# A change to a kernel

A Trainium2 kernel in raw Bass. Each change is traced through the code before it is run; then its result is given, and at the end why.

## The inputs

From the reference program:

~~~python
D_MODEL = 1024
BATCH = 1
SEQ = 256
DEPTH = 1
F32 = jnp.float32
RMS_EPS = 1e-6
N_ATTN_HEADS = 8
ATTN_HEAD_DIM = 64
ATTN_W = N_ATTN_HEADS * ATTN_HEAD_DIM
IDX_HEADS = 16
IDX_DIM = 32
IDX_Q = IDX_HEADS * IDX_DIM
TOPK_MAX = 256
Q_BLOCK = 64
N_BUCKETS = 32
MAX_DISTANCE = 128
RWKV_HEADS = 8
RWKV_HEAD = 64
RWKV_W = RWKV_HEADS * RWKV_HEAD
DECAY_LORA = 64
ICLR_LORA = 64
GATE_LORA = 128
RWKV_IN = 3 * RWKV_W + DECAY_LORA + ICLR_LORA + GATE_LORA
GN_EPS = 64e-5
RWKV_START = 3 * ATTN_W + IDX_Q + IDX_DIM + IDX_HEADS
N_IN = RWKV_START + RWKV_IN + 2 * D_MODEL
IN_SPLITS = (ATTN_W, 2 * ATTN_W, 3 * ATTN_W, 3 * ATTN_W + IDX_Q,
             3 * ATTN_W + IDX_Q + IDX_DIM, RWKV_START,
             RWKV_START + RWKV_IN, RWKV_START + RWKV_IN + D_MODEL)
RWKV_SPLITS = (RWKV_W, 2 * RWKV_W, 3 * RWKV_W, 3 * RWKV_W + DECAY_LORA,
               3 * RWKV_W + DECAY_LORA + ICLR_LORA)
N_EXPERTS = 64
N_GROUPS = 8
TOPK_GROUPS = 4
MOE_TOPK = 8
EXPERT_FF = 256
def setup_inputs(seed=0):
    out = dict(first_inputs(seed))
    for name, value in second_inputs(seed + 1).items():
        if name != "x":
            out[name + "_2"] = value
    return out
def setup_inputs(seed=0):
    import zlib
    import numpy as np
    out = dict(_drawn_inputs(seed))
    spreads = {}
    factors = {'k_k': 5.738,
     'k_a': 5.149,
     'lnx_g': 5.054,
     'lnx_b': 5.701,
     'ev_norm_2': 2.919,
     'diff_lq1_2': 8.0,
     'diff_subln_2': 5.138,
     'mla_g_cq_2': 8.0,
     'mla_g_ckv_2': 8.0,
     'od_norm_2': 6.136,
     'xa_norm_2': 8.0,
     'xa_mem_norm_2': 8.0,
     'final_norm_2': 2.819}
    for name, (base, spread) in spreads.items():
        noise = np.random.default_rng([zlib.crc32(name.encode()), seed]).standard_normal(out[name].shape)
        drawn = base * np.exp(spread * noise) if base else spread * noise
        out[name] = jnp.asarray(drawn.astype(out[name].dtype))
    for name, factor in factors.items():
        out[name] = (out[name] * factor).astype(out[name].dtype)
    return out
~~~

## The kernel

This version passes the check below. Parts that the changes do not touch are left out, as marked.

~~~python
import math
from contextlib import ExitStack
import numpy as np
import concourse.bass as bass
from concourse import mybir
F32 = mybir.dt.float32
FR = mybir.dt.float32r
I32 = mybir.dt.int32
ACT = mybir.ActivationFunctionType
ALU = mybir.AluOpType
AX = mybir.AxisListType
P = 128
S = 256
TT = S // P
D = 1024
DC = D // P
# ... lines 17 to 23 left out
NE = 64
FF = 256
EC = FF // P
CAP = 64
FIXED, WHOLE, TWINS, NOVF = 8, 32, 12, (S * 8) // (CAP + 1)
NBLK = FIXED + WHOLE + TWINS + NOVF
GRP = 8
# ... lines 31 to 44 left out
    _at += _rows
NCOL = _at
LAMBDA_INIT = 0.8 - 0.6 * math.exp(0.0)
def block_order():
    order = [("fixed", e) for e in range(FIXED)]
    whole, twin, more, loaded = 0, 0, 0, 0
# ... lines 51 to 57 stand in the diff
            order.append(("twin", WHOLE + 2 * twin))
            twin, loaded = twin + 1, loaded + 2
        else:
            order.append(("whole", whole))
            whole, loaded = whole + 1, loaded + 1
    return order
BLOCKS = block_order()
def first_rows():
    rows, n = [], 0
    for kind, i in BLOCKS:
        rows.append(CAP * (NBLK - NOVF + i) if kind == "more" else CAP * n)
        n += kind != "more"
    return rows
FIRST_ROW = first_rows()
def shape_constants():
# ... lines 73 to 93 left out
    tab = np.zeros((4, 2 * NBLK), np.float32)
    for n, (kind, i) in enumerate(BLOCKS):
        for half in range(2):
            at = 2 * n + half
            tab[0, at] = {"fixed": -(i + 1), "whole": i + 1, "twin": i + 1 + half, "more": MORE + i + 1}[kind]
            tab[1, at] = 0.0 if kind == "twin" else -32.0 * half - (CAP * i if kind == "more" else 0)
            if kind == "twin":
                tab[2, at] = FIRST_ROW[n] + 32 * half
            elif kind != "more" and half == 0:
                tab[2, at] = FIRST_ROW[n]
    tab[3, 0:4] = 0.5 + CAP * np.arange(4)
    tab = np.broadcast_to(tab, (P,) + tab.shape).copy()
    tab[:, 3, 4], tab[:, 3, 5] = t + 0.5, t + 1.0
    out["c_blocks"] = tab.reshape(P, -1)[:, 0:6 * NBLK + 6]
# ... lines 108 to 122 left out
class Stage:
# ... lines 124 to 140 left out
    def sbuf(self, name, shape, dtype=F32):
        return self.ctx.enter_context(self.nc.sbuf_tensor(f"{self.name}_{name}", shape, dtype))
    def sem(self, name):
        sem = self.ctx.enter_context(self.nc.semaphore(f"{self.name}_{name}"))
# ... lines 145 to 156 left out
class Weights:
    def __init__(self, nc, ctx):
        self.slots = ctx.enter_context(nc.sbuf_tensor("weight_ring", [P, RING, SLOT], F32))
        self.landed = [ctx.enter_context(nc.semaphore(f"weights_landed_{i}")) for i in range(RING)]
        self.filled = ctx.enter_context(nc.semaphore("banks_filled"))
# ... lines 162 to 168 left out
        self.held = self.expert = None
# ... lines 170 to 179 left out
    def load(self, sp, n):
        _, source, chunks, cols = self.items[n]
        if n >= RING:
            sp.wait_ge(self.filled, self.done_at[n - RING])
        dst = self.slots[:, n % RING, 0:chunks * cols].rearrange("p (c n) -> p c n", c=chunks)
        if isinstance(source, tuple):
# ... lines 186 to 189 left out
            if self.held != at:
                self.held = at
                self.expert = sp.value_load(self.chosen[0:1, at:at + 1], min_val=0, max_val=NE - 1)
            src = table[bass.DynSlice(self.expert, 1)].rearrange("o a n -> (o a) n").rearrange(how, p=P)
# ... lines 194 to 196 left out
class Hybrid:
# ... lines 198 to 208 left out
    def plan_weights(self):
# ... lines 210 to 237 left out
        wide("moe", "sh_gate", d["sh_gate"][0], False, 0, FF)
        wide("moe", "sh_up", d["sh_up"][0], False, 0, FF)
        wide("moe", "sh_down", d["sh_down"][0], True, 0, D)
        def expert(s, h, name, how, chunks, cols):
            kind, i = BLOCKS[s]
            if kind == "more":
                return
# ... lines 245 to 258 stand in the diff
        for j in range(6):
            early_kv("moe", j)
        early_kv("ev_norm", 6)
        ev = d["ev_w_in_2"][0]
        wide("ev_in", "ev_in", ev, False, 0, 1984)
        early_kv("mlan", 7)
# ... lines 265 to 298 left out
    def products(self, name, units):
# ... lines 300 to 307 left out
        whole = {u["item"] for u in units if u.get("operand") is not operand or operand is None}
        first_split = max(max(whole, default=-1) + 1, 1)
        if len(items) - first_split < 2:
            first_split = len(items)
        with Stage(nc, name) as st:
            filled, base = w.filled, w.n_filled
# ... lines 314 to 317 left out
            for i, u in enumerate(units):
                n[u["engine"]] += 1
                u["order"] = n[u["engine"]]
# ... lines 321 to 333 left out
            def splits(eng, who):
                at = [first_split]
                def upto(item):
                    while at[0] <= min(item, len(items) - 1):
                        i, k = at[0], at[0] - first_split
                        if who == "act":
                            w.arrived(eng, items[i])
                            if k >= 2:
                                eng.wait_ge(filled, done[i - 2])
# ... lines 343 to 349 left out
            with nc.Block() as block:
                self.weight_loads(block, name)
                @block.tensor
                def _(pe):
                    for i, u in enumerate(units):
                        if i >= BANKS:
                            old = units[i - BANKS]
                            pe.wait_ge(drained[old["engine"]], old["order"])
# ... lines 358 to 372 left out
                        mm.then_inc(filled, 1)
                def drains(eng, who):
# ... lines 375 to 385 left out
                    for i, u in enumerate(units):
                        upto(u["item"] + 1)
                        if u["engine"] == who:
                            eng.wait_ge(filled, base + i + 1)
                            if u["order"] > 1:
                                eng.wait_ge(drained[who], u["order"] - 1)
# ... lines 392 to 398 left out
    def start(self):
        nc, d, w, ps = self.nc, self.dram, self.w, self.psum
# ... lines 401 to 421 left out
        with Stage(nc, "start") as st:
# ... lines 423 to 429 left out
            (silu, repeated, x_turned, rows_turned, rows_copied, half_sum, summed, rooted, diag_made, spread, m4_made, cols_turned, cols_made,
# ... lines 431 to 433 left out
            later = [
                (self.wsmall[0:DH, 0:512], d["decay_up"][0]),
                (self.wsmall[DH:P, 512:1024], d["iclr_up"][0]),
                (self.wsmall[:, 1024:1536], d["gate_up"][0]),
# ... lines 438 to 448 left out
            with nc.Block() as block:
                self.weight_loads(block, "mod1")
                @block.scalar
                def _(act):
# ... lines 453 to 458 left out
                    nc.scalar.activation(c1[:], c1[:], ACT.Silu).then_inc(silu, 1)
# ... lines 460 to 480 left out
                def _(pe):
# ... lines 482 to 498 left out
                    for v in range(2):
                        for half in range(2):
                            j = 2 * v + half
                            for c in range(DC):
                                mm = nc.tensor.matmul(ps[half * DH:(half + 1) * DH, 6, v * DC + c:v * DC + c + 1],
# ... lines 504 to 509 left out
                def _(dve):
# ... lines 511 to 513 left out
                    dve.wait_ge(silu, 1)
# ... lines 515 to 531 left out
                    dve.wait_ge(w.filled, base + DC)
# ... lines 533 to 545 left out
    def matvec(self, pe, key, bank, k):
# ... lines 547 to 557 left out
        mm.then_inc(w.filled, 1)
# ... lines 559 to 566 left out
    def norm(self, name, x, dst, gain_dram, modulate=None, out_dram=None, tokens=None, normed=None):
        nc = self.nc
        with Stage(nc, name) as st:
# ... lines 570 to 573 left out
            landed, stored = st.sem("gain_landed"), st.sem("stored")
            half_sum, summed, rooted, ready, turned = (st.sem(s) for s in ("half_summed", "summed", "rooted", "ready", "turned"))
            drained, steps = {"act": st.sem("drained_by_act"), "dve": st.sem("drained_by_dve")}, st.sem("dve_steps")
            with nc.Block() as block:
# ... lines 578 to 585 left out
                def _(act):
# ... lines 587 to 591 left out
                    if out_dram is not None:
                        for t in range(TT):
                            act.wait_ge(ready, t + 1)
                            act.dma_start(out_dram[:, t, :], y[:, t, :]).then_inc(stored, 16)
                        act.wait_ge(stored, 16 * TT)
# ... lines 597 to 634 left out
        nc, ps = self.nc, self.psum
# ... lines 636 to 681 left out
    def norm_twice(self, loads, early):
        nc, ps, d = self.nc, self.psum, self.dram
        x, dst = self.x, self.hT
        with Stage(nc, "ev_norm") as st:
# ... lines 686 to 694 left out
            with nc.Block() as block:
# ... lines 696 to 708 left out
                def _(act):
# ... lines 710 to 726 left out
                    for t in range(TT):
                        nc.scalar.activation(x[:, t, :], y[:, t, :], ACT.Copy, scale=stat[:, 4 + t:5 + t]).then_inc(scaled, 1)
                    self.memory_unit_out(act, 6, 7, unit_at, unit_made)
                    act.wait_ge(unit_made, 1)
                    act.wait_ge(scaled, TT)
# ... lines 732 to 805 left out
    def rwkv(self):
        nc = self.nc
        with ExitStack() as keep, ExitStack() as projected:
# ... lines 809 to 812 left out
            def T(name, shape):
                return keep.enter_context(nc.sbuf_tensor("rw_" + name, shape, F32))
            SC = [P, 4, S]
            gate, bonus, A, R, V, yT = (T(n, SC) for n in ("gate", "bonus", "A", "R", "V", "yT"))
# ... lines 817 to 826 left out
    def rwkv_prepare(self, z, gate, bonus, A, B, K, R, V, pend):
        nc, col = self.nc, self.column
        SC = [P, 4, S]
        with Stage(nc, "rwprep") as st:
# ... lines 831 to 840 left out
            with nc.Block() as block:
# ... lines 842 to 920 left out
                def _(act):
# ... lines 922 to 949 left out
                    act.wait_ge(w.filled, base + DC)
                    a.activation(self.mod_rows[:, 0, :], self.psum[:, 0, :], ACT.Copy).then_inc(rows_copied, 1)
                    act.wait_ge(w.filled, base + 2 * DC)
                    a.activation(self.mod_rows[:, 1, :], self.psum[:, 1, :], ACT.Copy).then_inc(rows_copied, 1)
                    act.wait_ge(rows_copied, 2)
    def rwkv_chunks(self, head, B, K, V, BK, pend, gate, bonus, yT):
        nc = self.nc
        W = QH * DH
        with Stage(nc, "rwchunk") as st:
# ... lines 959 to 963 left out
            filled, act_done, steps = st.sem("filled"), st.sem("act_done"), st.sem("dve_steps")
# ... lines 965 to 973 left out
            with nc.Block() as block:
                self.weight_loads(block, "rwchunk1")
                @block.tensor
                def _(pe):
                    def scores(j):
# ... lines 979 to 990 left out
                        mm.then_inc(filled, 1)
                    def tokens(n):
# ... lines 993 to 998 left out
                        mm.then_inc(filled, 1)
# ... lines 1000 to 1010 left out
                def _(act):
                    def copy(dst, src, at):
                        act.wait_ge(filled, at)
# ... lines 1014 to 1019 left out
                def _(dve):
                    for j, at in ((1, 3), (2, 5), (3, 8)):
                        dve.wait_ge(filled, at)
# ... lines 1023 to 1194 left out
        self.g2 = self.keep("gate_2", [P, D], self.layer, "right")
# ... lines 1196 to 1263 left out
    def attend(self, name, units, scale, ns=1, neg_lam=None):
        nc, ps = self.nc, self.psum
        n = len(units)
        with Stage(nc, name) as st:
# ... lines 1268 to 1271 left out
            scored, maxed, exped, normed, turned, copied, valued, stored = (st.sem(x) for x in (
                "scored", "maxed", "exped", "normed", "turned", "copied", "valued", "stored"))
            steps = st.sem("dve_steps")
            with nc.Block() as block:
                self.weight_loads(block, name)
                @block.tensor
                def _(pe):
                    for i in range(-1, n + 2):
# ... lines 1280 to 1297 left out
                        if i >= 2:
                            u = i - 2
                            pe.wait_ge(copied, u + 1)
                            if u >= 2:
                                pe.wait_ge(stored, u - 1)
# ... lines 1303 to 1307 left out
                def _(dve):
                    v, ch = nc.vector, Chain(dve, steps)
                    for i in range(n + 2):
# ... lines 1311 to 1336 left out
                        if i >= 2:
# ... lines 1338 to 1340 left out
                            v.tensor_copy(dst, src).then_inc(stored, 1)
                    dve.wait_ge(stored, n)
# ... lines 1343 to 1361 left out
    def sparse_attention(self):
        nc, ps = self.nc, self.psum
# ... lines 1364 to 1366 left out
        with Stage(nc, "dsa_keep") as keep:
            bias = keep.sbuf("bias", [P, QH, TT, S])
            with Stage(nc, "dsa") as st:
# ... lines 1370 to 1374 left out
                vals, vout, stored, landed = st.sem("bias_values"), st.sem("bias_out"), st.sem("stored"), st.sem("landed")
# ... lines 1376 to 1382 left out
                with nc.Block() as block:
                    self.weight_loads(block, "dsa")
                    @block.tensor
                    def _(pe):
# ... lines 1387 to 1399 left out
                        for g, (name, i, _) in enumerate(gates):
# ... lines 1401 to 1407 left out
                            mm.then_inc(w.filled, 1)
                    @block.scalar
                    def _(act):
                        act.wait_ge(vout, 1)
                        act.dma_start(rows, brow[:]).then_inc(stored, 16)
                        act.wait_ge(stored, 16)
# ... lines 1414 to 1417 left out
                        for g, (_, i, dst) in enumerate(gates):
                            act.wait_ge(w.filled, base + g + 1)
# ... lines 1420 to 1463 left out
    def mix_and_project(self):
        nc = self.nc
        units = []
        with Stage(nc, "mixtmp") as st:
            tmp = st.sbuf("tmp", [P, 512])
            for src, gate, key in ((self.attnT, self.ga, "w_attn_br"), (self.rwT, self.gr, "w_rwkv_br")):
                for i in range(2):
                    for j in range(2):
                        m = 4 * i + 2 * j
                        def drain(eng, bank, chain, m=m, gate=gate, key=key):
                            b = bank.rearrange("p (c s) -> p c s", c=2)
                            t = tmp[:].rearrange("p (c s) -> p c s", c=2)
                            if key == "w_attn_br":
                                return nc.vector.tensor_tensor(self.hT[:, m:m + 2, :], b, gate[:, m:m + 2, :], ALU.mult)
                            chain.step(nc.vector.tensor_tensor(t, b, gate[:, m:m + 2, :], ALU.mult))
# ... lines 1479 to 1483 left out
        self.residual("out", "w_out", self.hT, DC, 0, gate=self.mod_row(0))
    def residual(self, name, key, srcT, nk, c0, gate=None):
        nc = self.nc
        with Stage(nc, name + "tmp") as st:
            tmp = st.sbuf("tmp", [P, TT, 256])
            units = []
            for i in range(4):
                u = self.to_tokens((key, i), srcT, nk, 0, 256, None, "dve")
                def drain(eng, bank, chain, i=i):
                    b = bank.rearrange("p (t n) -> p t n", t=TT)
                    x = self.x[:, :, i * 256:(i + 1) * 256]
                    if gate is None:
                        return nc.vector.tensor_tensor(x, x, b, ALU.add)
                    g = gate[:, i * 256:(i + 1) * 256].unsqueeze(1).to_broadcast([P, TT, 256])
# ... lines 1498 to 1502 left out
    def moe(self):
        nc, ps, w, d = self.nc, self.psum, self.w, self.dram
        NG, EG = 8, NE // 8
        K = self.keep
        self.memT, self.mkT, self.mv = K("memory_T", [P, DC, S]), K("memory_keys_T", [P, DC, S]), K("memory_values", [P, TT, D])
        with Stage(nc, "moe") as st:
# ... lines 1509 to 1520 left out
            NGRP, COLS = -(-NBLK // GRP), 2 * NBLK
# ... lines 1522 to 1524 left out
            order, cols, over = st.sbuf("order_key", [NE, NE]), st.sbuf("expert_columns", [NE, 12]), st.sbuf("over", [NE, NE])
# ... lines 1526 to 1529 left out
            key = st.sbuf("place_in_block", [P, TT, 2 * GRP * NGRP])
# ... lines 1531 to 1535 left out
            onehot = st.sbuf("onehot", [P, 2, TT, GRP * CAP], FR)
            xg = st.sbuf("block_tokens_T", [P, 2, DC, GRP * CAP])
            gu = st.sbuf("gate_up", [P, 2, FF])
            silu, hid = st.sbuf("silu", [P, 2, EC, CAP]), st.sbuf("hidden", [P, 2, EC, CAP])
            ob = st.sbuf("block_out", [P, 3, 512])
            acc = st.sbuf("expert_sum", [P, TT, D])
            rows = nc.dram_tensor("expert_rows", [NBLK * CAP, D], F32).ap()
            (steps, mask_made, placed, blocks_landed, place_read, place_turned, more_made, start_found, owner_made, key_found,
             key_made, edges_made, edges_spread, edge_made, chosen_made, xh_made, xl_made, sh_silu,
             sh_hidden, acc_made, onehot_made, gathered, xg_made, gu_made, turned, silu_made, hid_made, ob_made, row_made,
             added) = (st.sem(x) for x in (
# ... lines 1547 to 1550 left out
                 "gate_up_made", "gate_up_turned", "silu_made", "hidden_made", "block_out_made", "row_index_made", "row_added"))
            further_in_landed, further_out_landed, spare_cleared = (st.sem(x) for x in (
                "further_gate_up_landed", "further_down_landed", "spare_cleared"))
            mgain, mstat = st.sbuf("memory_gain", [P, DC]), st.sbuf("memory_stat", [P, 8])
            (mem_landed, mem_summed, mem_rooted, mem_diag, mem_spread, mem_turned, mem_made, kv_made) = (st.sem(x) for x in (
                "memory_landed", "memory_summed", "memory_rooted", "memory_diagonal_made", "memory_factors_spread", "memory_turned",
                "memory_made", "memory_kv_made"))
            stored = [st.sem(f"block_out_{i}_stored") for i in range(3)]
            fetched = self.fetched
# ... lines 1560 to 1572 stand in the diff
            for s in range(NBLK):
                for h in range(self.experts_in(s) if BLOCKS[s][0] != "more" else 0):
                    w.done_at[w.index[("exp_gate", s, h)]] = w.done_at[w.index[("exp_up", s, h)]] = up_at[s]
                    w.done_at[w.index[("exp_down", s, h)]] = down_at[s]
            kv_at = w.n_filled
            for j in range(6):
# ... lines 1579 to 1581 left out
            EDGE, PICK = GRP - 1, (9, 10, 11, 12, 13, 19, 21, 22)
            SPREAD, TURN = 2 * GRP + GRP - 1, [GRP * g + GRP - 1 for g in (3, 4, 5, 6)]
# ... lines 1584 to 1586 left out
            sh_s, sh_h = ob[:, 0, :].rearrange("p (c s) -> p c s", c=EC), ob[:, 1, :].rearrange("p (c s) -> p c s", c=EC)
            spare = {"exp_gate": self.mkT[:], "exp_up": self.mv[:].rearrange("p t (c n) -> p (t c) n", n=FF),
                     "exp_down": self.hT[:].rearrange("p (c k) n -> p c (k n)", c=EC)}
            def weights_of(name, s, h):
                return spare[name] if BLOCKS[s][0] == "more" else w.view((name, s, h))
            def arrived(pe, name, s, h):
                if BLOCKS[s][0] == "more":
                    pe.wait_ge(further_out_landed if name == "exp_down" else further_in_landed,
                               (16 if name == "exp_down" else 32) * (BLOCKS[s][1] + 1))
                else:
                    w.arrived(pe, (name, s, h))
            def turned_gate_up(s):
                return ps[:, 2 + s % 2 * 5, 0:S].rearrange("p (c n) -> p c n", c=EC)
            def chunks_in(i):
                r = i % GRP
                if i // GRP + 1 >= NGRP:
# ... lines 1603 to 1609 stand in the diff
                def _(pe):
                    for j, name in enumerate(("sh_gate", "sh_up")):
                        w.arrived(pe, (name, 0))
                        wv = w.view((name, 0))
                        for m in range(EC):
# ... lines 1615 to 1617 left out
                        mm.then_inc(w.filled, 1)
# ... lines 1619 to 1630 left out
                    for t in range(TT):
                        for k in range(EC):
                            for half in range(2):
                                mm = nc.tensor.matmul(ps[:, 3 + 2 * t + half, :], sh_h[:, k, t * P:(t + 1) * P],
                                                      wv[:, k, half * 512:(half + 1) * 512], start=(k == 0), stop=(k == EC - 1))
                    mm.then_inc(w.filled, 1)
                    def gather(g, c):
                        n = DC * g + c
                        if n >= 2:
                            pe.wait_ge(xg_made, n - 1)
                            if c == 0 and GRP * (g - 1) - 1 in TURN:
                                pe.wait_ge(mem_made, TURN.index(GRP * (g - 1) - 1) + 2)
                            elif c == 0 and GRP * (g - 1) - 1 == SPREAD:
                                pe.wait_ge(mem_made, 1)
                            elif c == 0 and GRP * (g - 1) - 1 == EDGE:
# ... lines 1646 to 1655 left out
                    def up(s):
                        n = self.experts_in(s)
                        for h in range(n):
                            arrived(pe, "exp_gate", s, h)
                            arrived(pe, "exp_up", s, h)
                        if s >= 2:
                            pe.wait_ge(gu_made, s - 1)
                        else:
                            pe.wait_ge(sh_hidden, 1)
                        if s % GRP == 0:
                            pe.wait_ge(xg_made, DC * (s // GRP + 1))
                        slots, c0 = CAP // n, s % GRP * CAP
                        for k in range(DC):
                            for j, name in enumerate(("exp_gate", "exp_up")):
                                for h in range(n):
                                    o = j * CAP + h * slots
                                    mm = nc.tensor.matmul(ps[o:o + slots, s % 2, 0:FF],
                                                          xg[:, s // GRP % 2, k, c0 + h * slots:c0 + (h + 1) * slots],
                                                          weights_of(name, s, h)[:, k, :], start=(k == 0), stop=(k == DC - 1),
                                                          skip_group_check=n > 1)
                        mm.then_inc(w.filled, 1)
                    def turn(s):
                        pe.wait_ge(gu_made, s + 1)
                        if s >= 2:
                            pe.wait_ge(hid_made, s - 1)
                        elif s == 1:
                            pe.wait_ge(key_made, 1)
                        for c in range(EC):
                            mm = nc.tensor.transpose(ps[:, 2 + s % 2 * 5, c * P:(c + 1) * P], gu[:, s % 2, bass.DynSlice(c, P, EC)], self.ident[:, :])
                        mm.then_inc(turned, 1)
                    def down(s):
                        n = self.experts_in(s)
                        for h in range(n):
                            arrived(pe, "exp_down", s, h)
                        pe.wait_ge(hid_made, s + 1)
                        if s >= 2:
                            pe.wait_ge(ob_made, s - 1)
                        slots = CAP // n
                        for k in range(EC):
                            for half in range(2):
                                for h in range(n):
                                    o = half * CAP + h * slots
                                    mm = nc.tensor.matmul(ps[o:o + slots, 5 + s % 2, :], hid[:, s % 2, k, h * slots:(h + 1) * slots],
                                                          weights_of("exp_down", s, h)[:, k, half * 512:(half + 1) * 512],
                                                          start=(k == 0), stop=(k == EC - 1), skip_group_check=n > 1)
                        mm.then_inc(w.filled, 1)
# ... lines 1702 to 1710 left out
                    up(0)
                    pe.wait_ge(owner_made, 1)
                    for t in range(TT):
                        found = ps[:, 7, t * COLS:(t + 1) * COLS]
                        nc.tensor.matmul(found, posT[:, t * P:(t + 1) * P], own[:, :], start=True, stop=False)
# ... lines 1716 to 1726 stand in the diff
                            pe.wait_ge(edges_made, 3)
                            pe.wait_ge(xg_made, DC * (i // GRP + 2))
                            nc.tensor.matmul(ps[:, 3, 0:3 * NE], ones[0:NE, :], posT[:, 0:3 * NE], start=True,
                                             stop=True).then_inc(edges_spread, 1)
                        elif i == SPREAD:
                            pe.wait_ge(mem_diag, TT)
                            pe.wait_ge(xg_made, DC * (i // GRP + 2))
                            nc.tensor.matmul(ps[:, 3, 0:S], ones, mdiag.rearrange("p t q -> p (t q)"), start=True,
                                             stop=True).then_inc(mem_spread, 1)
                        elif i in TURN:
                            pe.wait_ge(xg_made, DC * (i // GRP + 2))
                            for j in range(2):
                                for t in range(TT):
                                    o = j * S + t * P
# ... lines 1741 to 1748 stand in the diff
                @block.scalar
                def _(act):
                    def gathered_out(g, c):
                        act.wait_ge(gathered, DC * g + c + 1)
                        nc.scalar.activation(xg[:, g % 2, c, :], ps[:, 3 + c % 2, :], ACT.Copy).then_inc(xg_made, 1)
                    def gate_up(s):
                        act.wait_ge(w.filled, up_at[s])
                        if s >= 2:
                            act.wait_ge(turned, s - 1)
                        nc.scalar.activation(gu[:, s % 2, :], ps[:, s % 2, 0:FF], ACT.Copy).then_inc(gu_made, 1)
                    def gate(s):
                        act.wait_ge(turned, s + 1)
                        if s >= 2:
                            act.wait_ge(hid_made, s - 1)
                        nc.scalar.activation(silu[:, s % 2], turned_gate_up(s)[:, :, 0:CAP], ACT.Silu).then_inc(silu_made, 1)
                    def further(m, names):
                        if m == NOVF:
                            return
                        at = 2 * BLOCKS.index(("more", m))
                        e = act.value_load(chosen[0:1, at:at + 1], min_val=0, max_val=NE - 1)
                        used = act.value_load(chosen[0:1, COLS + at:COLS + at + 1], min_val=0, max_val=1)
                        for name in names:
                            act.dma_start(spare[name], d[name][0][bass.DynSlice(e, 1)].rearrange("o a n -> (o a) n").rearrange(
                                "(p c) n -> p c n", p=P), cond=used).then_inc(
                                    further_out_landed if name == "exp_down" else further_in_landed, 16)
                    def store(s):
                        act.wait_ge(ob_made, s + 1)
                        for half in range(2):
                            act.dma_start(rows[FIRST_ROW[s]:FIRST_ROW[s] + CAP, half * 512:(half + 1) * 512],
                                          ob[half * CAP:(half + 1) * CAP, s % 3, :]).then_inc(stored[s % 3], 16)
# ... lines 1779 to 1781 left out
                    act.wait_ge(w.filled, base + 1)
                    nc.scalar.activation(sh_s, ps[:, 0, :].rearrange("p (c s) -> p c s", c=EC), ACT.Silu).then_inc(sh_silu, 1)
                    act.wait_ge(w.filled, base + 3)
                    for t in range(TT):
                        for half in range(2):
                            nc.scalar.activation(acc[:, t, half * 512:(half + 1) * 512], ps[:, 3 + 2 * t + half, :],
                                                 ACT.Copy).then_inc(acc_made, 1)
# ... lines 1789 to 1812 stand in the diff
                        elif i == 18:
                            act.wait_ge(mem_summed, 1)
                            nc.scalar.activation(mstat[:, 2:4], mstat[:, 0:2], ACT.Sqrt).then_inc(mem_rooted, 1)
                    for j in range(6):
                        self.memory_unit_out(act, j, KV_BANKS[j], kv_at + j + 1, kv_made)
                    act.wait_ge(kv_made, 6)
                @block.vector
                def _(dve):
# ... lines 1821 to 1848 left out
                    dve.wait_ge(w.filled, base + 2)
                    v.tensor_tensor(sh_h, ps[:, 1, :].rearrange("p (c s) -> p c s", c=EC), sh_s, ALU.mult).then_inc(sh_hidden, 1)
                    def onehots(g, places, n):
                        for t in range(TT):
                            v.tensor_tensor(onehot[:, g % 2, t, :].rearrange("p (s n) -> p s n", n=n),
                                            places[:, t, :].unsqueeze(2).to_broadcast([P, GRP * CAP // n, n]),
                                            count[:, 0:n].unsqueeze(1).to_broadcast([P, GRP * CAP // n, n]),
# ... lines 1856 to 1861 left out
                    v.scalar_tensor_tensor(out=order[:], in0=ps[0:NE, 7, 2 * NE:3 * NE], scalar=float(CAP), in1=count[0:NE, :],
                                           op0=ALU.mult, op1=ALU.subtract).then_inc(place_read, 1)
                    dve.wait_ge(place_read, 1)
                    onehots(0, pos[:, :, 0:GRP], CAP)
                    ch.step(v.memset(order[:, 0:FIXED], -BIG))
                    ch.step(v.scalar_tensor_tensor(out=order_of, in0=tokens_of, scalar=float(CAP), in1=tab[3][0:NE, 4:5],
                                                   op0=ALU.mult, op1=ALU.subtract))
                    ch.step(v.tensor_scalar(over[:], order[:], order_of, None, ALU.is_gt))
# ... lines 1870 to 1872 left out
                    ch.step(v.tensor_scalar(slots_of, place_of, WHOLE + 0.5, CAP / 2, ALU.is_lt, ALU.mult))
                    ch.step(v.tensor_scalar(slots_of, slots_of, CAP / 2, None, ALU.add))
# ... lines 1875 to 1883 left out
                    ch.step(v.scalar_tensor_tensor(out=shift_of, in0=start_of, scalar=float(CAP), in1=slots_of, op0=ALU.mult, op1=ALU.subtract))
# ... lines 1885 to 1897 left out
                    onehots(1, key[:, :, 2 * GRP:4 * GRP], CAP // 2)
# ... lines 1899 to 1908 left out
                    def row_edges():
                        ch.step(v.tensor_tensor_reduce(out=ownm[:], in0=own[:], in1=tab[2][0:NE, :], scale=1.0, scalar=0.0,
                                                       op0=ALU.mult, op1=ALU.add, accum_out=row_of))
                        ch.step(v.scalar_tensor_tensor(out=further_row_of, in0=shift_of, scalar=float(CAP * (NBLK - NOVF)), in1=row_of,
# ... lines 1913 to 1918 left out
                        ch.step(v.tensor_tensor(addr[:], addr[:], wide(2), ALU.mult))
                        ch.step(v.tensor_tensor(addr[:], addr[:], wide(1), ALU.add))
                        ch.step(v.tensor_tensor(addr[:], addr[:], pos[:], ALU.add))
                    def pick(k):
                        for src, dst in ((addr, rowf), (sel, share)):
# ... lines 1924 to 1945 stand in the diff
                        if i == 1:
                            shares()
                        elif i == 2:
                            ranks()
                        elif i == 3:
                            row_edges()
                        elif i == EDGE:
# ... lines 1953 to 1955 left out
                        elif i == EDGE + 1:
                            addresses()
                        elif i in PICK:
                            pick(PICK.index(i))
                        elif i == SPREAD + 1:
                            v.tensor_scalar(row[:], rowf[:], -1.0, None, ALU.add).then_inc(row_made, 1)
                        elif i in (14, 15):
                            t = i - 14
                            dve.wait_ge(acc_made, 4)
                            ch.step(v.tensor_tensor(acc[:, t, :], acc[:, t, :], self.g2[:], ALU.mult))
                            ch.step(v.tensor_tensor(self.x[:, t, :], self.x[:, t, :], acc[:, t, :], ALU.add))
                        elif i in (16, 17):
# ... lines 1968 to 1974 left out
                        elif i == 20:
# ... lines 1976 to 1979 left out
                        elif i == SPREAD:
# ... lines 1981 to 1983 left out
                        elif i in TURN:
                            b = TURN.index(i)
                            dve.wait_ge(mem_turned, b + 1)
                            for j in range(2):
                                scaled = v.scalar_tensor_tensor(out=self.memT[:, 2 * b + j, :], in0=ps[:, 3, j * S:(j + 1) * S],
# ... lines 1989 to 1994 stand in the diff
                        if n >= 2:
                            dve.wait_ge(added, n - 1)
                        v.scalar_tensor_tensor(out=self.x[:, t, :], in0=self.fetch_buffer(xg, n), scalar=share[:, t, k:k + 1],
                                               in1=self.x[:, t, :], op0=ALU.mult, op1=ALU.add).then_inc(added, 1)
                    dve.wait_ge(added, 16)
                @block.gpsimd
                def _(pool):
# ... lines 2002 to 2004 left out
                    for j in range(3):
                        pool.wait_ge(stored[j], 32 * ((NBLK - j + 2) // 3))
# ... lines 2007 to 2012 left out
    def memory_unit(self, pe, j, bank):
        nc, w, ps = self.nc, self.w, self.psum
# ... lines 2015 to 2023 left out
        mm.then_inc(w.filled, 1)
    def memory_unit_out(self, act, j, bank, filled_at, made):
        act.wait_ge(self.w.filled, filled_at)
# ... lines 2027 to 2030 left out
    def experts_in(self, s):
        return 2 if BLOCKS[s][0] == "twin" else 1
# ... lines 2033 to 2050 left out
    def rope(self, v, ch, src, dst, tmp, cos, sin):
        lo, hi = slice(0, 32), slice(32, 64)
        ix = (slice(None),) * (len(src.shape) - 1)
# ... lines 2054 to 2068 left out
        nc, ps, d = self.nc, self.psum, self.dram
# ... lines 2070 to 2254 left out
    def odd_mixer(self):
        nc, ps = self.nc, self.psum
        NH = 16
        with Stage(nc, "odmix") as outer, Stage(nc, "odd") as top:
# ... lines 2259 to 2275 left out
            with Stage(nc, "sb") as st:
                ln, sp, pr = (st.sbuf(x, [P, 2, 2, TT * S]) for x in ("ln", "softplus", "prob"))
                zm = st.sbuf("z_masked", [P, 3, 2, TT * S])
                scored, lned, spd, summed, argd, exped, valued, stored, steps, asteps, cl, made = (st.sem(x) for x in (
                    "scored", "ln_done", "softplus_done", "summed", "arg_done", "exped", "valued", "stored", "steps", "act_steps",
                    "const_landed", "const_made"))
                flat = lambda t: t[:].rearrange("p t s -> p (t s)").unsqueeze(1).to_broadcast([P, 2, TT * S])
                with nc.Block() as block:
                    self.weight_loads(block, "sb")
                    @block.tensor
                    def _(pe):
# ... lines 2287 to 2298 left out
                        for i in range(1, NU + 2):
# ... lines 2300 to 2315 left out
                            if i >= 2:
                                u = i - 2
                                pe.wait_ge(exped, u + 1)
                                if u >= 2:
                                    pe.wait_ge(stored, u - 1)
# ... lines 2321 to 2348 left out
                    def _(dve):
# ... lines 2350 to 2352 left out
                        for i in range(NU + 2):
# ... lines 2354 to 2368 left out
                            if i >= 2:
                                u = i - 2
                                dve.wait_ge(valued, u + 1)
                                v.tensor_copy(oT[:, u, :], ps[:, 6 + u % 2, 0:S]).then_inc(stored, 1)
                        dve.wait_ge(stored, NU)
# ... lines 2374 to 2405 left out
    def mlp(self, i):
        nc, ps, w = self.nc, self.psum, self.w
        NG = 16
        with Stage(nc, f"mlps{i}") as st:
            hid = st.sbuf("hidden", [P, 2 * NG, S])
# ... lines 2411 to 2428 left out
            with nc.Block() as block:
                self.weight_loads(block, f"mlpd{i}")
                @block.tensor
                def _(pe):
                    for g in range(NG):
# ... lines 2434 to 2448 left out
                        mm.then_inc(w.filled, 1)
                @block.scalar
                def _(act):
                    for g in range(1, NG):
                        w.arrived(act, (("mlp_w2", i), g))
                        if g >= 3:
                            act.wait_ge(w.filled, base + g - 1)
                        nc.scalar.activation(wh[:, g % 2], w.view((("mlp_w2", i), g)), ACT.Copy).then_inc(high_made, 1)
                        nc.scalar.activation(hh[:, g % 2], hid[:, 2 * g:2 * g + 2, :], ACT.Copy).then_inc(high_made, 1)
                @block.vector
                def _(dve):
# ... lines 2460 to 2467 left out
                    dve.wait_ge(w.filled, base + NG)
                    for t in range(TT):
                        for half in range(2):
                            x = self.x[:, t, half * 512:(half + 1) * 512]
                            nc.vector.tensor_tensor(x, x, ps[:, 2 * t + half, :], ALU.add).then_inc(added, 1)
# ... lines 2473 to 2504 left out
~~~

## The check

Each version is built for the chip and then run in the instruction-level simulator with its race detector on. The run must end, and the outputs must be finite and agree with the reference within bounds. A version can fail by a data race, a semaphore race, a deadlock, NaN or inf, wrong values, a read of memory that it has not written, or a refusal by the build. The simulator fills memory that was never written with NaN and refuses most reads of bytes that still belong to an earlier tile.

## Change 1, to the kernel above

~~~diff
--- before.py
+++ after.py
@@ -51,7 +51,7 @@
     rest = WHOLE + TWINS + NOVF
     for n in range(rest):
         due = (WHOLE + 2 * TWINS) * n / rest
-        if more < NOVF and (loaded > due or whole + twin == WHOLE + TWINS):
+        if order[-1][0] != "more" and more < NOVF and loaded > due:
             order.append(("more", more))
             more += 1
         elif twin < TWINS and twin * WHOLE <= whole * TWINS:
@@ -245,14 +245,19 @@
             table = d[name][0]
             source = table[i].rearrange(how, p=P) if kind == "fixed" else (table, how, 2 * s + h)
             w.plan("moe", (name, s, h), source, chunks, cols)
-        for s in range(NBLK + 2):
-            if s < NBLK:
-                for h in range(self.experts_in(s)):
-                    expert(s, h, "exp_gate", "(p c) n -> p c n", DC, FF)
-                    expert(s, h, "exp_up", "(p c) n -> p c n", DC, FF)
-            if s >= 2:
-                for h in range(self.experts_in(s - 2)):
-                    expert(s - 2, h, "exp_down", "(p c) n -> p c n", EC, D)
+        def up_weights(s):
+            for h in range(self.experts_in(s) if s < NBLK else 0):
+                expert(s, h, "exp_gate", "(p c) n -> p c n", DC, FF)
+                expert(s, h, "exp_up", "(p c) n -> p c n", DC, FF)
+        def down_weights(s):
+            for h in range(self.experts_in(s) if s >= 0 else 0):
+                expert(s, h, "exp_down", "(p c) n -> p c n", EC, D)
+        up_weights(0)
+        for s in range(0, NBLK, 2):
+            up_weights(s + 1)
+            up_weights(s + 2)
+            down_weights(s - 1)
+            down_weights(s)
         kv = d["xa_wkv_2"][0].rearrange("(p c) n -> p c n", p=P)
         def early_kv(stage, j):
             w.plan(stage, (("xa_wkv", 0), j), kv[:, :, j * FF:(j + 1) * FF], DC, FF)
@@ -1560,13 +1565,14 @@
             w.chosen, w.chosen_ready = chosen, chosen_made
             base = w.n_filled
             up_at, down_at, n = {}, {}, base + 3
-            for i in range(-1, NBLK + 1):
-                if i + 1 < NBLK:
-                    n += 1
-                    up_at[i + 1] = n
-                if i >= 1:
-                    n += 1
-                    down_at[i - 1] = n
+            up_at[0] = n = n + 1
+            for i in range(0, NBLK, 2):
+                for s in (i + 1, i + 2):
+                    if s < NBLK:
+                        up_at[s] = n = n + 1
+                for s in (i - 1, i):
+                    if s >= 0:
+                        down_at[s] = n = n + 1
             w.n_filled = n
             for j, name in enumerate(("sh_gate", "sh_up", "sh_down")):
                 w.done_at[w.index[(name, 0)]] = base + j + 1
@@ -1603,7 +1609,7 @@
                     return ()
                 if i < GRP:
                     return (2 * r - 4, 2 * r - 3) if 2 <= r < 6 else ()
-                return (0, 1) if r == 0 else (r + 1,) if r < GRP - 1 else ()
+                return ((0, 1), (2,), (3,), (4,), (5, 6), (7,), (), ())[r]
             with nc.Block() as block:
                 self.weight_loads(block, "moe")
                 @block.tensor
@@ -1716,11 +1722,7 @@
                         nc.tensor.matmul(found, shift[:, :], ownm[:, :], start=False, stop=True)
                     nc.tensor.matmul(ps[0:1, 7, 2 * COLS:3 * COLS], tab[3][0:NE, 5:6], own[:, :], start=True,
                                      stop=True).then_inc(key_found, 1)
-                    for i in range(NBLK + 1):
-                        if i + 1 < NBLK:
-                            up(i + 1)
-                        if i < NBLK:
-                            turn(i)
+                    def beside(i):
                         for c in chunks_in(i):
                             gather(i // GRP + 1, c)
                         if i == EDGE:
@@ -1741,8 +1743,18 @@
                                     mm = nc.tensor.transpose(ps[:, 3, o:o + P], h2[:, t, bass.DynSlice(2 * TURN.index(i) + j, P, DC)],
                                                              self.ident[:, :])
                             mm.then_inc(mem_turned, 1)
+                    for i in range(0, NBLK, 2):
+                        for s in (i + 1, i + 2):
+                            if s < NBLK:
+                                up(s)
+                        for s in (i, i + 1):
+                            if s < NBLK:
+                                turn(s)
+                        for s in (i, i + 1):
+                            beside(s)
                         if i >= 1:
                             down(i - 1)
+                        down(i)
                     pe.wait_ge(mem_made, 5)
                     for j in range(6):
                         self.memory_unit(pe, j, KV_BANKS[j])
@@ -1789,24 +1801,30 @@
                     for c in range(DC):
                         gathered_out(0, c)
                     gate_up(0)
-                    for i in range(NBLK + 2):
+                    def gate_up_and_next(s):
+                        gate_up(s)
+                        if BLOCKS[s][0] == "more":
+                            further(BLOCKS[s][1] + 1, ("exp_gate", "exp_up"))
+                    for i in range(0, NBLK + 3, 2):
                         if i + 1 < NBLK:
-                            gate_up(i + 1)
-                        if i < NBLK:
-                            gate(i)
+                            gate_up_and_next(i + 1)
+                        for s in (i - 3, i - 2):
+                            if 0 <= s < NBLK:
+                                store(s)
+                                if BLOCKS[s][0] == "more":
+                                    further(BLOCKS[s][1] + 1, ("exp_down",))
+                        for s in (i, i + 1):
+                            if s < NBLK:
+                                gate(s)
+                        if i + 2 < NBLK:
+                            gate_up_and_next(i + 2)
+                        for s in (i, i + 1):
+                            for c in chunks_in(s):
+                                gathered_out(s // GRP + 1, c)
                         if i == 2:
                             act.wait_ge(chosen_made, 1)
                             act.wait_ge(spare_cleared, 2)
                             further(0, ("exp_gate", "exp_up", "exp_down"))
-                        elif i + 1 < NBLK and BLOCKS[i + 1][0] == "more":
-                            further(BLOCKS[i + 1][1] + 1, ("exp_gate", "exp_up"))
-                        for c in chunks_in(i):
-                            gathered_out(i // GRP + 1, c)
-                        if i >= 2:
-                            store(i - 2)
-                            if BLOCKS[i - 2][0] == "more":
-                                further(BLOCKS[i - 2][1] + 1, ("exp_down",))
-                        if i == 3:
                             act.wait_ge(xl_made, TT)
                             act.dma_start(h2[:], d["mem_2"][0].rearrange("(t p) n -> p t n", p=P)).then_inc(mem_landed, 16)
                             act.dma_start(mgain[:], d["xa_mem_norm_2"][0].rearrange("(p c) -> p c", p=P)).then_inc(mem_landed, 16)
@@ -1924,22 +1942,21 @@
                             ch.step(v.scalar_tensor_tensor(out=picked[:], in0=rank[:], scalar=k + 1.0, in1=src[:],
                                                            op0=ALU.is_equal, op1=ALU.mult))
                             ch.step(v.tensor_reduce(dst[:, :, k], picked[:], AX.X, ALU.add))
-                    for i in range(NBLK + 1):
-                        if i < NBLK:
-                            dve.wait_ge(silu_made, i + 1)
-                            if i >= 2:
-                                dve.wait_ge(w.filled, down_at[i - 2])
-                            v.tensor_tensor(hid[:, i % 2], turned_gate_up(i)[:, :, CAP:P], silu[:, i % 2], ALU.mult).then_inc(hid_made, 1)
-                        if i >= 1:
-                            s = i - 1
-                            dve.wait_ge(w.filled, down_at[s])
-                            if s >= 3:
-                                dve.wait_ge(stored[s % 3], 32 * (s // 3))
-                            for half in range(2):
-                                at_half = slice(half * CAP, (half + 1) * CAP)
-                                scaled = v.tensor_tensor(ob[at_half, s % 3, :], ps[at_half, 5 + s % 2, :],
-                                                       self.g2[at_half, half * 512:(half + 1) * 512], ALU.mult)
-                            scaled.then_inc(ob_made, 1)
+                    def hidden(s):
+                        dve.wait_ge(silu_made, s + 1)
+                        if s >= 2:
+                            dve.wait_ge(w.filled, down_at[s - 2])
+                        v.tensor_tensor(hid[:, s % 2], turned_gate_up(s)[:, :, CAP:P], silu[:, s % 2], ALU.mult).then_inc(hid_made, 1)
+                    def scaled_out(s):
+                        dve.wait_ge(w.filled, down_at[s])
+                        if s >= 3:
+                            dve.wait_ge(stored[s % 3], 32 * (s // 3))
+                        for half in range(2):
+                            at_half = slice(half * CAP, (half + 1) * CAP)
+                            scaled = v.tensor_tensor(ob[at_half, s % 3, :], ps[at_half, 5 + s % 2, :],
+                                                   self.g2[at_half, half * 512:(half + 1) * 512], ALU.mult)
+                        scaled.then_inc(ob_made, 1)
+                    def between(i):
                         g = i // GRP + 2
                         if i % GRP == GRP // 2 and g < NGRP:
                             onehots(g, key[:, :, 2 * g * GRP:2 * (g + 1) * GRP], CAP // 2)
@@ -1989,6 +2006,15 @@
                                                               scalar=mgain[:, 2 * b + j:2 * b + j + 1], in1=mfactor,
                                                               op0=ALU.mult, op1=ALU.mult)
                             scaled.then_inc(mem_made, 1)
+                    for i in range(0, NBLK, 2):
+                        for s in (i, i + 1):
+                            if s < NBLK:
+                                hidden(s)
+                        for s in (i - 1, i):
+                            if s >= 0:
+                                scaled_out(s)
+                        between(i)
+                        between(i + 1)
                     for n in range(16):
                         k, t = n // 2, n % 2
                         dve.wait_ge(fetched[n % 8], 16 * (n // 8 + 1))
~~~

### Trace

1. Diff, in order.
- `block_order`: the "more" test, so `BLOCKS` and `FIRST_ROW`.
- Weight plan: order of ring items.
- `up_at`/`down_at`: values of `w.filled`.
- `chunks_in`: steps of the token gathers (`xg`, banks 3, 4).
- PE loop: pairs of blocks, with `beside` (banks 0, 1, 2, 7, 3, 4, 5, 6).
- ACT loop: pairs; places of `store`, `further` and the `h2`/`mgain` loads.
- DVE loop: `hidden`, `scaled_out`, `between` in pairs.

2. Does the block order still hold every block? NOVF = 2048 // 65 = 31, NBLK = 83, rest = 75, due = 56n/75. The fallback `or whole + twin == ...` is gone, so the counts are run by hand.
- From n=0: twin, more, whole, more, whole, more, whole, twin (n=7, loaded 7), more, whole.
- Middle: n=38 gives twin 7 with loaded 30; n=39 more 17; n=50 whole 22, n=51 twin 9 with loaded 40, n=52 more 22.
- End: n=70 twin 12 with loaded 54; n=71, due 53.01, more 30; n=72 whole 31 with loaded 55; n=73, due 54.51, more 31; n=74 whole 32.

Totals are 12, 32 and 31, with no two "more" adjacent. `BLOCKS.index(("more", m))` finds every m below 31. The last block, 82, is whole; the last "more" is 81; the first is 9.

3. Do ring order, PE order and counts agree? All three begin with up 0. For even i they give up i+1, up i+2, down i-1, down i. With NBLK odd the last trip is i=82: no up, then down 81 and down 82. `up_at[0]` = base+4, `up_at[1]` = base+5, `up_at[2]` = base+6, `down_at[0]` = base+7. The total is base+3+166, and `beside` increments other semaphores, so `kv_at` fits. `up_at[0] = n = n + 1` assigns the same value to both. The loader waits on `done_at[n - RING]` in the order in which PE finishes. RING is left out, but one product still needs at most four items, as before.

4. Can the pair schedule deadlock?
- PE up(i+2) waits `gu_made` i+1, the gate_up(i) that ACT issued in trip i-2.
- turn(i+1) waits `gu_made` i+2; ACT's gate_up(i+1) opens trip i and needs only up i+1 and turn i-1. It also waits `hid_made` i, hidden(i-1) from DVE's trip i-2.
- ACT's store(i-3), store(i-2) need scaled_out(i-2), from DVE's trip i-2.
- gate(i+1) needs turn(i+1) and hidden(i-1).
- DVE's hidden(i+1) needs down i-1 of this PE trip; that needs hidden(i-1) and scaled_out(i-3), both older.
- scaled_out(i) needs store(i-3), issued by ACT early in trip i.

In trip 0, turn(1) waits `key_made`, produced before DVE's loop. No cycle appears.

5. `beside(i)` and `beside(i+1)` now precede down(i), while `between(i)` follows scaled_out(i). Does any `beside` need a value from its own pair's `between`?
- EDGE = 7, trip 6: `edges_made` 3 belongs with `row_edges` at 3, trip 2; the increments themselves are left out.
- SPREAD = 23, trip 22: `mem_diag` belongs to the work at 20; its lines are partly left out.
- `mem_summed` comes from 16 and 17, trip 16, and ACT uses it at 18, an even index that is still reached.
- TURN = 31, 39, 47, 55: DVE waits `mem_turned` after PE has issued it in the same trip.
- gather(5,0), at 32, waits `mem_made` 2 from between(31), trip 30.

These dependencies point backwards.

6. Are gathers early enough? up(16) is issued in trip 14 and waits `xg_made` 24. The new tuple ends chunk 7 at r=5, step 13, trip 12. up(8), trip 6, waits 16; its chunks end at step 5. The old order would have placed chunk 7 at r=6, in the same trip as that up, after it. EDGE's `xg_made` 16 is met in trip 4. Overwrite of `xg`: at step 16 group 3 takes slot 1, whose last reader is up(15), and ACT's gate_up(15) waited `up_at[15]`. `onehot` for group 4 is written in between(20), after down 20, which follows the gathers of group 2.

7. Spare weights exist once. Can a load overwrite a reader, or come after its waiter?
- Gate and up: `further` follows gate_up(s), which waits `up_at[s]`, so PE has read them.
- Down: it follows store(s), whose `ob_made` s+1 comes after `down_at[s]`.
- For odd s = 9, the down load is issued at trip 12, before gate(12); block 11 needs it in PE's down(11), trip 12, and ACT's store(9) waits only for DVE trip 10.
- For even s, store(s) is in trip s+2 before gate(s+2), and down(s+2) is later in that trip.
- An odd "more" followed at once by another would wait for a load two trips later; step 2 shows none exists.

Landed counts of 32(m+1) and 16(m+1) stay one round at a time.

8. Buffers and banks. up(s) to bank s%2 waits gate_up(s-2). turn(s) to bank 2 or 7 waits hidden(s-2), which itself waited for gate(s-2). down(s) to bank 5+s%2 waits scaled_out(s-2). `gu`, `silu` and `hid` have two slots, guarded by `turned` s-1, `hid_made` s-1 and `down_at[s-2]`. `ob` has three, guarded by `stored[s % 3]` at 32(s//3); for s=3 that is 32, store(0), in ACT trip 2. The Trainium skill makes a PSUM access of two engines to one bank and quadrant an error; each such pair above has a wait.

9. ACT tail: `range(0, NBLK + 3, 2)` ends at 84, storing 81 and 82. The pool waits 32·28 on `stored[0]`, blocks 0 to 81 by threes, which is 28 blocks. chunks_in(84) has 84//8+1 = 11, not below NGRP = 11, and returns (). PE's last down still waits `hid_made` 83, so the memory units find banks 0, 1, 2 and 7 read.

10. The `h2` load moves to trip 2. Does it lose a guard? Before it, ACT has still done gate_up(4), gate(3) and the gathered chunks of step 3; only store(1), with `ob_made` 2, has moved behind. `act.wait_ge(xl_made, TT)` stays and names the reader it protects. Whether another piece of `h2` is read in between(1) is in lines left out; nothing printed shows one. For `chosen_made`, DVE can run through between(3) by then, further than before.

11. Weighing. No certain fault is found. The riskiest new access is the spare `exp_down` reload, now stored in pairs; it is closed by `order[-1][0] != "more"` together with `act.wait_ge(ob_made, s + 1)`. What remains open is unseen lines, among them those around `h2` and the edge semaphores. The forecast is a pass.

Verdict before the run: it passes the check (chance of passing: 86 in 100).

### Result

The version passed the check. It also gave the right result on a Trainium2 chip.

## Why change 1 passed

A near version deadlocked:

~~~text
DeadlockException: Deadlock detected!
simulate(): machine quiescent with 5 timeline(s) still parked — deadlock:
  Core 0: PE waits for ACT, ACT waits for PE.
  Core 0: PE is stuck at I-6644 (EventSemaphore, just before kernel.py:1704): moe_further_down_landed (Sem128) is 16 and must be >= 32. ACT I-9815 (DMACopy, kernel.py:1783) would add 16, but comes 11 instructions after I-9782, where ACT is stuck; 29 more instructions would add to it.
[cut]
~~~

From that version to this one:

~~~diff
--- before.py
+++ after.py
@@ -52,5 +52,5 @@
     for n in range(rest):
         due = (WHOLE + 2 * TWINS) * n / rest
-        if more < NOVF and (loaded > due or whole + twin == WHOLE + TWINS):
+        if order[-1][0] != "more" and more < NOVF and loaded > due:
             order.append(("more", more))
             more += 1
~~~

The easiest thing to break is the single spare buffer for `exp_down`. Block m+1 of kind "more" can load it only after `store(s)` of "more" block m, because `further(BLOCKS[s][1] + 1, ("exp_down",))` follows that store.

The paired ACT loop stores an odd block s in trip s+3, after `gate_up_and_next(i + 1)`. PE runs `down(s)` and `down(s + 1)` together in trip s+1.

Under the old order, n=1 and n=2 both have `loaded` 2 above `due` (0.75 and 1.49), so blocks 9 and 10 are "more" 0 and 1. PE in trip 10 then needs 16 · 2 = 32 in `down(10)`. The load stands in ACT's trip 12, behind `gate_up(13)`, which needs `up(13)`, issued by PE only after `down(10)`.

The message fits: PE has 16 and needs 32 on `moe_further_down_landed`, and the `DMACopy` comes 11 instructions after the point where ACT is stuck. That point is likely the `w.filled` wait of `gate_up(13)`; the message does not name it.

`order[-1][0] != "more"` turns block 10 into a whole block and "more" 1 into block 11. `down(11)` is in trip 12, behind `up(13)`, so ACT reaches the load. The rule comes from the code: in-order queues and one buffer.

The trace in hindsight. The forecast was right. Step 7 decided it, with step 2's count, which recounts exactly: 12 twins, 32 wholes, 31 "more", none adjacent. Step 7 named the very case in which the near version deadlocked. One phrase there is false: "would wait for a load two trips later". `down(10)` is in trip 10 and the load in trip 12, which is the next trip of the step-2 loop.

Step 3 rested on the left-out value of RING, step 5 on left-out increments, and step 10 on left-out readers of `h2`. The passing run and the correct chip result found no fault in these places; they do not show which lines guard them.

To carry over. When a loop is regrouped into pairs around a buffer that exists once, place the reload and its next user in each engine's new order, for odd and even indices, and check whether the block order can put two users side by side.
